# A change to a kernel

A Trainium2 kernel in raw Bass. Each change is traced through the code before it is run; then its result is given, and at the end why.

## The inputs

From the reference program:

~~~python
D_MODEL = 1024
BATCH = 1
SEQ = 512
DEPTH = 1
DEC_BATCH = 8
DEC_SEQ = 16
PAST_LEN = 1024
CHUNK = 64
GLA_BLOCK = 16
EPS = 1e-6
SSD_HEADS = 16
SSD_HEAD_DIM = 64
SSD_INNER = SSD_HEADS * SSD_HEAD_DIM
SSD_GROUPS = 2
SSD_STATE = 128
SSD_CONV = 4
SSD_CONV_DIM = SSD_INNER + 2 * SSD_GROUPS * SSD_STATE
GLA_HEADS = 4
GLA_DK = 128
GLA_DV = 256
GLA_RANK = 16
GLA_TAU = 16.0
ML_HEADS = 4
ML_DK = 256
ML_DV = 256
ML_INNER = ML_HEADS * ML_DV
FFN_HIDDEN = -(-8 * D_MODEL // (3 * 256)) * 256
IN_SPLITS = (SSD_INNER, SSD_CONV_DIM, SSD_HEADS,
             GLA_HEADS * GLA_DK, GLA_HEADS * GLA_DK, GLA_HEADS * GLA_DV,
             GLA_HEADS * GLA_DV, GLA_RANK,
             ML_HEADS * ML_DK, ML_HEADS * ML_DK, ML_INNER,
             ML_HEADS, ML_HEADS, ML_INNER,
             3 * D_MODEL)
IN_DIM = sum(IN_SPLITS)
kernel_name = 'gated_parallel_ssd_gla_mlstm_stream_step'
~~~

The reference program's inputs, by name, type and shape:

~~~text
x_prompt: float32 [1, 512, 1024]
x_sample: float32 [8, 16, 1024]
c_prompt: float32 [1, 1024]
c_sample: float32 [8, 1024]
state_ssd_conv: float32 [1, 8, 3, 1536]
state_ssd: float32 [1, 8, 16, 64, 128]
state_gla: float32 [1, 8, 4, 128, 256]
state_mlstm_c: float32 [1, 8, 4, 256, 256]
state_mlstm_n: float32 [1, 8, 4, 256]
state_mlstm_m: float32 [1, 8, 4]
w_ada: float32 [1, 1024, 6144]
b_ada: float32 [1, 6144]
g_pre_mix: float32 [1, 1024]
g_post_mix: float32 [1, 1024]
g_pre_ffn: float32 [1, 1024]
g_post_ffn: float32 [1, 1024]
w_in: float32 [1, 1024, 12840]
ssd_conv_w: float32 [1, 4, 1536]
ssd_conv_b: float32 [1, 1536]
ssd_dt_bias: float32 [1, 16]
ssd_a_log: float32 [1, 16]
ssd_d: float32 [1, 16]
ssd_norm: float32 [1, 1024]
gla_w_gate: float32 [1, 16, 512]
gla_b_gate: float32 [1, 512]
gla_norm: float32 [1, 1024]
ml_b_i: float32 [1, 4]
ml_b_f: float32 [1, 4]
ml_b_o: float32 [1, 1024]
ml_norm: float32 [1, 1024]
b_branch: float32 [1, 3072]
w_br_ssd: float32 [1, 1024, 1024]
w_br_gla: float32 [1, 1024, 1024]
w_br_ml: float32 [1, 1024, 1024]
w_out: float32 [1, 1024, 1024]
w_ffn_gate: float32 [1, 1024, 2816]
w_ffn_up: float32 [1, 1024, 2816]
w_ffn_down: float32 [1, 2816, 1024]
~~~

## The kernel

This version passes the check below. Parts that the changes do not touch are left out, as marked.

~~~python
from contextlib import ExitStack
import numpy as np
import concourse.bass as bass
from concourse import mybir
F32 = mybir.dt.float32
F32R = mybir.dt.float32r
ALU = mybir.AluOpType
ACT = mybir.ActivationFunctionType
AX = mybir.AxisListType.X
P = 128
D = 1024
KT = D // P
SEQ, DEC_B, DEC_S = 512, 8, 16
T = SEQ + DEC_B * DEC_S
# ... lines 15 to 17 left out
NSTREAM = 1 + DEC_B
# ... lines 19 to 23 left out
FF = 2816
EPS = 1e-6
NEG = -1e30
CB = 512
C_Z, C_XBC, C_DT = 0, 1024, 2560
# ... lines 29 to 95 left out
def adaln(nc, consts, c_all, w_ada, b_ada, mod):
    NCH = 6 * D // CB
    with ExitStack() as stack:
# ... lines 99 to 101 left out
        c_t = m.sb("c_t", [P, KT, NSTREAM])
        w = m.sb("w", [P, 3, KT, CB])
        bias = m.sb("bias", [NSTREAM, 6 * D])
        rows = m.sb("rows", [NSTREAM, 6 * D])
        ct_ps = m.ps("ct_ps", [P, KT, NSTREAM])
        acc = m.ps("acc", [P, 2, CB])
# ... lines 108 to 112 left out
        w_k = w_ada[0].rearrange("(k p) n -> p k n", p=P)
        with nc.Block() as block:
            @block.sync
            def _(sp):
# ... lines 117 to 119 left out
                for s in range(3):
                    sp.dma_start(w[:, s], w_k[:, :, s * CB:(s + 1) * CB]).then_inc(w_in[s], 16)
                with sp.Fori(0, NCH // 3 - 1) as i:
                    for s in range(3):
                        col = sp.snap(i * (3 * CB) + (3 + s) * CB)
                        sp.wait_ge(w_used, i * 3 + s + 1)
                        sp.dma_start(w[:, s], w_k[:, :, bass.ds(col, CB)]).then_inc(w_in[s], 16)
                sp.wait_ge(row_done, NCH + 2)
                sp.dma_start(mod, rows[:]).then_inc(stored, 16)
# ... lines 129 to 134 left out
            def _(pe):
                pe.wait_ge(silu_done, 1)
                for k in range(KT):
# ... lines 138 to 141 left out
                with pe.Fori(0, NCH // 6) as i:
                    for j in range(6):
# ... lines 144 to 146 left out
                        for k in range(KT):
                            last = nc.tensor.matmul(acc[0:NSTREAM, j % 2, :], c_t[:, k, :], w[:, s, k, :],
                                                    start=(k == 0), stop=(k == KT - 1))
                        last.then_inc(w_used, 1)
            @block.vector
            def _(dve):
# ... lines 153 to 156 left out
                with dve.Fori(0, NCH // 2) as i:
                    for j in range(2):
                        dve.wait_ge(w_used, i * 2 + j + 1)
                        at = bass.ds(i * (2 * CB) + j * CB, CB)
                        nc.vector.tensor_tensor(rows[:, at], acc[0:NSTREAM, j, :], bias[:, at],
                                                ALU.add).then_inc(row_done, 1)
def load_modulation(sp, dst, mod, part, sem, sample):
    src = mod[:, part * D:(part + 1) * D]
# ... lines 165 to 170 left out
def split_tile(nc, m, consts, act_hi, act_lo):
    tr = m.ps("tr", [P, 2, 4, P])
    tr_done, tr_hi, tr_lo = m.sem("tr_done"), m.sem("tr_hi"), m.sem("tr_lo")
    ident = consts("ident")
    def at(t, q):
        return slice(None), slice(4 * q, 4 * q + 4), slice(t * P, (t + 1) * P)
    def transpose(pe, n, rows):
        for q in range(2):
            pe.wait_ge(tr_lo, n * 2 + q + 1)
            for k in range(4):
                last = nc.tensor.transpose(tr[:, q, k, :], rows[:, (4 * q + k) * P:(4 * q + k + 1) * P], ident)
            last.then_inc(tr_done, 1)
    def hi(act, n, t):
        for q in range(2):
            act.wait_ge(tr_done, n * 2 + q + 1)
            nc.scalar.activation(act_hi[at(t, q)], tr[:, q], ACT.Copy).then_inc(tr_hi, 1)
    def lo(dve, n, t):
        for q in range(2):
            dve.wait_ge(tr_hi, n * 2 + q + 1)
# ... lines 190 to 196 stand in the diff
        squares = m.sb("squares", [P, D])
        stat = m.sb("stat", [P, 2, NT, 4])
        loaded = [m.sem("loaded0"), m.sem("loaded1")]
        stored = [m.sem("stored0"), m.sem("stored1")]
        mod_in = m.sem("mod_in")
        sum_done, mean_done, root_done = m.sem("sum_done"), m.sem("mean_done"), m.sem("root_done")
        x_free, y_done, h_done = m.sem("x_free"), m.sem("y_done"), m.sem("h_done")
        n_mod = 0
        if post is not None:
            gate_part, g_post, residual, dst = post
            res, y = m.sb("res", [P, 2, D]), m.sb("y", [P, 2, D])
            gate, gp = m.sb("gate", [P, 2, D]), m.sb("gp", [P, D])
            n_mod += 16 * (2 + DEC_B)
        if pre is not None:
            shift_part, scale_part, g_pre = pre
            h = m.sb("h", [P, 2, D])
            mods, gq = m.sb("mods", [P, 2, 2, D]), m.sb("gq", [P, D])
            transpose, hi, lo, tr_lo = split_tile(nc, m, consts, act_hi, act_lo)
            n_mod += 16 * (1 + 2 * (1 + DEC_B))
        steps = (post is not None) + (pre is not None)
        per_tile = 32 if post is not None else 16
        with nc.Block() as block:
            @block.sync
            def _(sp):
                def load(t):
                    if t >= 2:
                        sp.wait_ge(x_free, t - 1)
                    sp.dma_start(x[:, t % 2, :], source(t)).then_inc(loaded[t % 2], 16)
                    if post is not None:
                        sp.dma_start(res[:, t % 2, :], residual(t)).then_inc(loaded[t % 2], 16)
                load(0)
                if post is not None:
                    sp.dma_start(gp[:], rows_of(g_post, P)).then_inc(mod_in, 16)
                    for v in range(2):
                        load_modulation(sp, gate[:, v, :], mod, gate_part, mod_in, v == 1)
                if pre is not None:
                    sp.dma_start(gq[:], rows_of(g_pre, P)).then_inc(mod_in, 16)
                    for v in range(2):
                        for k, part in enumerate((shift_part, scale_part)):
                            load_modulation(sp, mods[:, v, k, :], mod, part, mod_in, v == 1)
                load(1)
                if st is not None:
                    st.load(sp, 0, 0, first)
                for t in range(NT):
                    if t + 2 < NT:
                        load(t + 2)
# ... lines 243 to 248 stand in the diff
            @block.scalar
            def _(act):
                def stats(n, k, src, t):
                    nc.scalar.activation(squares[:], src, ACT.Square, accum_out=stat[:, k, t, 0:1]
                                         ).then_inc(sum_done, 1)
                    act.wait_ge(mean_done, n + 1)
                    nc.scalar.activation(stat[:, k, t, 2:3], stat[:, k, t, 1:2], ACT.Sqrt).then_inc(root_done, 1)
                for t in range(NT):
                    act.wait_ge(loaded[t % 2], per_tile * (t // 2 + 1))
                    stats(steps * t, 0, x[:, t % 2, :], t)
                    if steps == 2:
                        act.wait_ge(y_done, t + 1)
# ... lines 261 to 270 stand in the diff
                    dve.drain().then_inc(tr_lo, 2)
                if st is not None:
                    dve.drain().then_inc(st.lo_done, 1)
                dve.wait_ge(mod_in, n_mod)
                for v in range(2):
                    if post is not None:
                        nc.vector.tensor_tensor(gate[:, v, :], gate[:, v, :], gp[:], ALU.mult)
                    if pre is not None:
                        nc.vector.scalar_tensor_tensor(mods[:, v, 1, :], mods[:, v, 1, :], 1.0, gq[:], ALU.add,
                                                       ALU.mult)
                dve.drain()
                def apply(n, k, dst, src, factor, addend, t, read=None):
                    dve.wait_ge(sum_done, n + 1)
                    nc.vector.tensor_scalar(stat[:, k, t, 1:2], stat[:, k, t, 0:1], 1.0 / D, EPS, ALU.mult,
                                            ALU.add).then_inc(mean_done, 1)
                    dve.wait_ge(root_done, n + 1)
                    nc.vector.reciprocal(stat[:, k, t, 3:4], stat[:, k, t, 2:3])
                    dve.drain()
                    nc.vector.scalar_tensor_tensor(dst, src, stat[:, k, t, 3:4], factor, ALU.mult, ALU.mult)
                    dve.drain()
                    return nc.vector.tensor_tensor(dst, dst, addend, ALU.add)
                for t in range(NT):
                    v, s = (0 if t < NPT else 1), t % 2
                    if post is not None:
                        if t >= 2:
                            dve.wait_ge(stored[s], 16 * (t // 2))
                        apply(steps * t, 0, y[:, s, :], x[:, s, :], gate[:, v, :], res[:, s, :], t
                              ).then_inc(y_done, 1)
                        dve.wait_ge(y_done, t + 1)
                        dve.drain().then_inc(x_free, 1)
                    if pre is not None:
                        if t >= 2:
                            dve.wait_ge(tr_lo, 2 * t)
                        n, k = (2 * t + 1, 1) if post is not None else (t, 0)
                        src = y[:, s, :] if post is not None else x[:, s, :]
                        apply(n, k, h[:, s, :], src, mods[:, v, 1, :], mods[:, v, 0, :], t).then_inc(h_done, 1)
                        if post is None:
# ... lines 308 to 317 stand in the diff
                    for t in range(NT):
                        pe.wait_ge(h_done, t + 1)
                        transpose(pe, t, h[:, t % 2, :])
class Stream:
    def __init__(self, nc, stack, tag, act_hi, act_lo):
        self.nc, self.act_hi, self.act_lo = nc, act_hi, act_lo
        m = self.m = Ctx(nc, stack, tag)
        self.extra = {}
        self.raw = m.sb("raw", [P, KT, CB])
        self.hi = m.sb("hi", [P, 2, KT, CB], F32R)
        self.lo = m.sb("lo", [P, 2, KT, CB], F32R)
        self.acc = m.ps("acc", [P, 2, CB])
        self.loaded, self.hi_done = m.sem("loaded"), m.sem("hi_done")
        self.lo_done = m.sem("lo_done")
        self.used = m.sem("used")
        self.acc_full = m.sem("acc_full")
        self.acc_read = m.sem("acc_read")
    def load(self, sp, n, s, pieces):
        if not (isinstance(n, int) and n == 0):
            sp.wait_ge(self.lo_done, snapped(sp, n + 1))
        for dst, src in pieces:
            sp.dma_start(dst, src).then_inc(self.loaded, 16)
    def split_hi(self, act, n, s, kt=KT):
        act.wait_ge(self.loaded, n * 32 + 32 + (self.extra.get(n, 0) if isinstance(n, int) else 0))
# ... lines 342 to 351 stand in the diff
        nc = self.nc
        ahi, alo = act or (self.act_hi, self.act_lo)
        n = len(kts)
        tok = slice(t * P, (t + 1) * P)
        for j, k in enumerate(kts):
            wl, wh = self.lo[:, s, k0 + k, c0:c0 + cols], self.hi[:, s, k0 + k, c0:c0 + cols]
            out = self.acc[:, u % 2, 0:cols]
            nc.tensor.matmul(out, ahi[:, k, tok], wl, start=(j == 0), stop=False)
            nc.tensor.matmul(out, alo[:, k, tok], wh, start=False, stop=False)
            last = nc.tensor.matmul(out, ahi[:, k, tok], wh, start=False, stop=(j == n - 1))
        last.then_inc(self.acc_full, 1)
    def unit_cm(self, pe, u, s, j, half):
        nc = self.nc
        tok = slice(half * HALF, (half + 1) * HALF)
        col = slice(j * P, (j + 1) * P)
        out = self.acc[:, u % 2, 0:HALF]
        for k in range(KT):
            nc.tensor.matmul(out, self.lo[:, s, k, col], self.act_hi[:, k, tok], start=(k == 0), stop=False)
            nc.tensor.matmul(out, self.hi[:, s, k, col], self.act_lo[:, k, tok], start=False, stop=False)
            last = nc.tensor.matmul(out, self.hi[:, s, k, col], self.act_hi[:, k, tok], start=False,
                                    stop=(k == KT - 1))
        last.then_inc(self.acc_full, 1)
def snapped(eng, value):
    return value if isinstance(value, int) else eng.snap(value)
def w_halves(st, w_k, col):
    h = KT // 2
    return [(st.raw[:, q * h:(q + 1) * h, :], w_k[:, q * h:(q + 1) * h, bass.ds(col, CB)]) for q in range(2)]
def paired(eng, n0, count, peel=0):
# ... lines 380 to 382 left out
    if pairs:
        with eng.Fori(0, pairs) as i:
# ... lines 385 to 388 left out
def in_projections(nc, st, w_in, bias_sources, pt, pm):
    segs = [("CM", "copy", C_XBC, R_XBC, 3), ("CM", "copy", C_GQ, R_GQ, 2), ("CM", "copy", C_MQ, R_MQ, 4),
            ("TM", "silu", C_Z, S_Z, 2), ("TM", "copy", C_GV, S_GV, 2), ("TM", "silu", C_GR, S_GR, 2),
            ("TM", "copy", C_MV, S_MV, 2), ("TM", "gate", C_MO, S_MO, 8)]
    w_k = w_in[0].rearrange("(k p) n -> p k n", p=P)
    NS = 5
    with ExitStack() as stack:
        m = Ctx(nc, stack, "ip_")
        tm_out = m.sb("tm_out", [P, NS, CB])
# ... lines 398 to 400 left out
        st.extra[sum(seg[4] for seg in segs)] = 16
        tm_stored = [m.sem("tm_stored%d" % s) for s in range(NS)]
        cm_stored = [m.sem("cm_stored%d" % s) for s in range(4)]
        def walk(eng, body):
            n0 = u0 = 0
            tm = cm = 0
            for seg in segs:
                kind, how, col, dst, count = seg
                per = 8 if kind == "CM" else 5
                for off, s in paired(eng, n0, count, peel=1 if seg is segs[-1] else 0):
                    body(seg, n0 + off, off, s, off * per + u0, off + (cm if kind == "CM" else tm),
                         (u0 + per * ((s - n0) % 2)) % 2)
                n0 += count
                u0 += per * count
                if kind == "CM":
                    cm += count
                else:
                    tm += count
            return n0, u0, tm, cm
        with nc.Block() as block:
            @block.sync
            def _(sp):
# ... lines 423 to 429 stand in the diff
                st.load(sp, n, n % 2, [(st.raw[:, :, d:d + w], w_k[:, :, c:c + w])
                                       for d, c, w in ((0, C_DT, 16), (16, C_GLR, 16), (32, C_MI, 8))])
            @block.scalar
            def _(act):
                for s in tm_stored + cm_stored:
                    act.drain().then_inc(s, 16)
                def body(seg, n, off, s, u, r, bank0):
                    kind, how, _, dst, _ = seg
                    st.split_hi(act, n + 1, 1 - s)
                    if kind == "CM":
                        for j in range(8):
                            row = snapped(act, off * CB + (dst + (j // 2) * P))
                            act.wait_ge(st.acc_full, u + j + 1)
                            act.wait_ge(cm_stored[j % 4], (r * 2 + j // 4) * 16 + 16)
                            nc.scalar.activation(cm_out[:, j % 4, :], st.acc[:, (bank0 + j) % 2, 0:HALF],
                                                 ACT.Copy).then_inc(st.acc_read, 1)
                            act.wait_ge(st.acc_read, u + j + 3)
                            act.dma_start(pt[bass.ds(row, P), (j % 2) * HALF:(j % 2 + 1) * HALF],
                                          cm_out[:, j % 4, :]).then_inc(cm_stored[j % 4], 16)
                        return
                    c = snapped(act, off * CB + dst)
                    for t in range(NT):
# ... lines 452 to 462 left out
                        act.dma_start(pm[t * P:(t + 1) * P, bass.ds(c, CB)], tm_out[:, t, :]
# ... lines 464 to 478 left out
            def _(dve):
                dve.wait_ge(bias_in, 32)
                def body(seg, n, off, s, u, r, bank0):
                    st.split_lo(dve, n + 1, 1 - s)
                    if seg[1] == "gate":
                        at = bass.ds(snapped(dve, off * CB), CB)
# ... lines 485 to 508 left out
def convolution(nc, consts, pt, conv_w, conv_b, history, cvt, xtm, out_prompt, out_sample):
# ... lines 510 to 512 left out
    with ExitStack() as stack:
# ... lines 514 to 535 left out
        with nc.Block() as block:
            @block.sync
            def _(sp):
# ... lines 539 to 541 left out
                with sp.Fori(0, NC // 2) as i:
# ... lines 543 to 555 left out
            def _(dve):
# ... lines 557 to 562 left out
                with dve.Fori(0, NC // 2) as i:
# ... lines 564 to 590 left out
            def _(act):
# ... lines 592 to 596 left out
                with act.Fori(0, NC // 2) as i:
# ... lines 598 to 614 left out
            def _(pe):
# ... lines 616 to 621 left out
                with pe.Fori(0, NC // 2) as i:
# ... lines 623 to 631 left out
def tiles(eng, tile):
    with eng.Fori(0, NPT) as i:
        tile(i, i + 1, False)
    tile(NPT, NPT + 1, True)
def stream_pairs(eng, body):
    with eng.Fori(0, DEC_B // 2) as i:
        for s in range(2):
            body(i, s)
def ssd(nc, consts, cvt, xtm, pm, dt_bias, a_log, d_skip, norm, state_in, state_prompt, state_sample, y_out):
    H, N, G = SSD_H, SSD_N, 2
    HG = H // G
    with ExitStack() as stack:
# ... lines 644 to 674 left out
        with nc.Block() as block:
            @block.sync
            def _(sp):
# ... lines 678 to 680 left out
                def tile(i, v, smp):
                    t0 = snapped(sp, i * P)
                    t0p = bass.ds(t0, P)
                    v, stores = snapped(sp, v), snapped(sp, i * 16 + 16)
# ... lines 685 to 689 left out
                    if smp:
                        for s in range(2):
                            sp.dma_start(s_in[:, s], state_rows[s]).then_inc(E("s_in%d" % s), 16)
                        with sp.Fori(0, DEC_B // 2 - 1) as j:
# ... lines 694 to 759 left out
            def _(dve):
# ... lines 761 to 764 left out
                def tile(i, v, smp):
# ... lines 766 to 780 left out
                    nc.vector.tensor_tensor(sm[:, TA, :], ps_a[:, H:2 * H], sm[:, AC, :], ALU.subtract
                                            ).then_inc(E("tail"), 1)
                    for g in range(G):
                        dve.wait_ge(E("dexp"), i * 4 + 2 * g + 2)
                        dve.wait_ge(E("scores"), v)
                        part = w[:, g * HG:(g + 1) * HG, :]
                        nc.vector.tensor_tensor(part, part, over(ps_s[:, g * P:(g + 1) * P], 1, HG), ALU.mult
# ... lines 788 to 819 left out
                    for g in range(G):
                        nc.vector.tensor_tensor(y[:, g * 512:(g + 1) * 512].rearrange("p (h q) -> p h q", h=HG),
                                                ps_i[:, g, :].rearrange("p (h q) -> p h q", h=HG),
                                                over(sm[:, EA, g * HG:(g + 1) * HG], 2, SSD_P), ALU.mult)
# ... lines 824 to 852 left out
            def _(pe):
# ... lines 854 to 856 left out
                def tile(i, v, smp):
# ... lines 858 to 879 left out
                    for g in range(G):
                        pe.wait_ge(E("w"), i * 2 + g + 1)
                        for h in range(g * HG, (g + 1) * HG):
                            nc.tensor.matmul(ps_y[:, g, (h % HG) * SSD_P:(h % HG + 1) * SSD_P], w[:, h, :],
# ... lines 884 to 931 left out
def gla(nc, consts, pt, pm, w_gate, b_gate, norm, state_in, state_prompt, state_sample, y_out):
# ... lines 933 to 937 left out
    with ExitStack() as stack:
# ... lines 939 to 951 left out
        qg, kt = m.sb("qg", [P, H, P]), m.sb("kt", [P, H, P])
# ... lines 953 to 974 left out
        with nc.Block() as block:
            @block.sync
            def _(sp):
                sp.dma_start(nrm[:], rows_of(norm, P)).then_inc(E("par_in"), 16)
                sp.dma_start(gb[:], rows_of(b_gate, P)).then_inc(E("par_in"), 16)
                sp.dma_start(gw[:], w_gate).then_inc(E("par_in"), 16)
                def tile(i, vv, smp):
                    tok = bass.ds(snapped(sp, i * P), P)
                    vv = snapped(sp, vv)
# ... lines 984 to 988 left out
                    if smp:
# ... lines 990 to 992 left out
                        with sp.Fori(0, DEC_B // 2 - 1) as j:
# ... lines 994 to 1048 left out
            def _(dve):
# ... lines 1050 to 1053 left out
                def tile(i, vv, smp):
# ... lines 1055 to 1063 left out
                    nc.vector.scalar_tensor_tensor(la[:], la[:], 0.0, la_abs[:], ALU.min, ALU.subtract)
# ... lines 1065 to 1070 left out
                    def arg(j):
                        if j < n_l:
# ... lines 1073 to 1075 left out
                            nc.vector.tensor_tensor(e[:, :, 0, :], r, b[:, :, 0, :], ALU.subtract)
                            nc.vector.tensor_tensor(e[:, :, 1, :], b[:, :, 1, :], r, ALU.subtract)
                        elif j == n_l:
                            nc.vector.tensor_copy(ex[:, j % 2], bc[:])
                        else:
                            end, w = ends(smp)
                            e = flat(ex[:, j % 2]).rearrange("p (n w) -> p n w", w=w)
                            nc.vector.tensor_tensor(e, end, flat(bc[:]).rearrange("p (n w) -> p n w", w=w),
                                                    ALU.subtract)
                        dve.drain().then_inc(E("arg"), 1)
                    def factor(j):
# ... lines 1087 to 1098 left out
                        else:
                            nc.vector.tensor_tensor(kt[:], ex[:, j % 2], qk[:, 1], ALU.mult
                                                    ).then_inc(E("kt"), 1)
# ... lines 1102 to 1161 left out
            def _(pe):
# ... lines 1163 to 1165 left out
                def tile(i, vv, smp):
# ... lines 1167 to 1192 left out
                    pe.wait_ge(E("kt"), vv)
                    for h in range(H):
                        last = nc.tensor.transpose(ps_a[:, h * P:(h + 1) * P], kt[:, h, :], ident)
# ... lines 1196 to 1231 left out
def mlstm(nc, consts, pt, pm, b_i, b_f, norm, c_in, n_in, m_in, out_prompt, out_sample, y_out):
    H, V, K = ML_H, ML_V, ML_K
    V1 = V + 1
    U, G, F, MT, MI, WI, EM, WT, DC, DEN, REC = range(11)
    with ExitStack() as stack:
# ... lines 1237 to 1272 left out
        with nc.Block() as block:
            @block.sync
            def _(sp):
# ... lines 1276 to 1280 left out
                def tile(i, vv, smp):
                    tok = bass.ds(snapped(sp, i * P), P)
                    vv = snapped(sp, vv)
# ... lines 1284 to 1289 left out
                    if smp:
                        c_half(sp, 0)
                        with sp.Fori(0, DEC_B - 1) as j:
# ... lines 1293 to 1304 left out
            def _(act):
                act.drain().then_inc(E("y_out"), 16)
                act.drain().then_inc(E("c_out"), 16)
                def tile(i, vv, smp):
# ... lines 1309 to 1327 left out
                    if smp:
# ... lines 1329 to 1345 left out
                        with act.Fori(0, DEC_B) as b:
# ... lines 1347 to 1370 left out
            def _(dve):
# ... lines 1372 to 1376 left out
                def tile(i, vv, smp):
# ... lines 1378 to 1382 left out
                    nc.vector.scalar_tensor_tensor(gt[:, H:2 * H], gt[:, H:2 * H], 0.0, gt2[:, 2, :], ALU.min,
                                                   ALU.subtract).then_inc(E("lf"), 1)
# ... lines 1385 to 1388 left out
                    nc.vector.tensor_tensor(sm[:, U, :], gt[:, 0:H], fm[:, 0, :], ALU.subtract
# ... lines 1390 to 1396 left out
                    nc.vector.tensor_tensor(sm[:, WI, :], sm[:, MI, :], sm[:, G, :], ALU.subtract)
# ... lines 1398 to 1402 left out
                    nc.vector.tensor_tensor(gt2[:, 2, :], gt2[:, 0, :], gt2[:, 1, :], ALU.subtract)
# ... lines 1404 to 1417 left out
                    if smp:
# ... lines 1419 to 1434 left out
                        with dve.Fori(0, DEC_B) as b:
# ... lines 1436 to 1493 left out
            def _(pe):
                pe.drain().then_inc(E("inter"), 1)
                pe.wait_ge(E("par_in"), 80)
                def tile(i, vv, smp):
# ... lines 1498 to 1585 left out
                    with pe.Fori(0, DEC_B) as b:
# ... lines 1587 to 1616 left out
def merge_branches(nc, consts, st, act_hi, act_lo, ys, weights, gates, sink):
    NB = 3
    g_t = gates.rearrange("(t p) n -> p t n", p=P)
    with ExitStack() as stack:
        m = Ctx(nc, stack, "mb_")
        y = m.sb("y", [P, 2, D])
        gate = m.sb("gate", [P, 2, NT, CB])
        merged = m.sb("merged", [P, NT, D])
        product = m.sb("product", [P, 2, CB])
        out = m.sb("out", [P, 2, CB])
        transpose, hi, lo, tr_lo = split_tile(nc, m, consts, act_hi, act_lo)
# ... lines 1628 to 1632 left out
        with nc.Block() as block:
            @block.sync
            def _(sp):
# ... lines 1636 to 1639 left out
                def load_w(i, c):
                    st.load(sp, i * 2 + c, c, w_halves(st, weights[i].rearrange("(k p) n -> p k n", p=P), c * CB))
                def load_gate(i, c):
                    if i > 0:
                        sp.wait_ge(merge_done, i * 2 * NT + (c - 1) * NT)
                    col = i * D + c * CB
                    sp.dma_start(gate[:, c], g_t[:, :, col:col + CB]).then_inc(gate_in[c], 16)
# ... lines 1647 to 1666 left out
            def _(act):
                for s in stored:
                    act.drain().then_inc(s, 16)
                st.split_hi(act, 0, 0)
                for t in range(NT - 1):
                    hi(act, t, t)
                def product_steps(i):
                    st.split_hi(act, i * 2 + 1, 1)
                    hi(act, i * NT + NT - 1, NT - 1)
                    st.split_hi(act, i * 2 + 2, 0)
                    for t in range(NT - 1):
                        hi(act, i * NT + NT + t, t)
                with act.Fori(0, NB) as i:
                    product_steps(i)
                st.split_hi(act, 2 * NB + 1, 1)
                hi(act, NB * NT + NT - 1, NT - 1)
                for c in range(2):
                    for t in range(NT):
# ... lines 1685 to 1691 left out
                        act.dma_start(sink(t)[:, c * CB:(c + 1) * CB], out[:, n % 2, :]).then_inc(stored[n % 2], 16)
# ... lines 1693 to 1695 left out
            def _(dve):
                dve.drain().then_inc(tr_lo, 2)
                dve.drain().then_inc(st.lo_done, 1)
                nc.vector.memset(merged[:], 0.0)
                st.split_lo(dve, 0, 0)
                for t in range(NT - 1):
                    lo(dve, t, t)
                def merge(i, c, t):
# ... lines 1704 to 1708 left out
                    part = merged[:, t, c * CB:(c + 1) * CB]
# ... lines 1710 to 1713 left out
                with dve.Fori(0, NB) as i:
                    merge(i, 0, 0)
                    st.split_lo(dve, i * 2 + 1, 1)
                    merge(i, 0, 1)
                    lo(dve, i * NT + NT - 1, NT - 1)
# ... lines 1719 to 1721 left out
                    st.split_lo(dve, i * 2 + 2, 0)
                    for t in range(1, NT):
                        merge(i, 1, t)
                        lo(dve, i * NT + NT + t - 1, t - 1)
                st.split_lo(dve, 2 * NB + 1, 1)
                lo(dve, NB * NT + NT - 1, NT - 1)
            @block.tensor
            def _(pe):
# ... lines 1730 to 1752 left out
                with pe.Fori(0, NB - 1) as i:
# ... lines 1754 to 1759 left out
HG = 256
def gu_pieces(st, w_gate, w_up, c):
    return [(st.raw[:, :, j * HG:(j + 1) * HG], w.rearrange("(k p) n -> p k n", p=P)[:, :, bass.ds(c, HG)])
            for j, w in enumerate((w_gate, w_up))]
def ffn(nc, st, w_gate, w_up, w_down, act_hi, act_lo, sink):
    NG = FF // HG
    with ExitStack() as stack:
        m = Ctx(nc, stack, "ff_")
        total = m.sb("total", [P, NT, D])
        sg = m.sb("sg", [P, 2, HALF])
        f = m.sb("f", [P, 2, HALF])
        f_hi = m.sb("f_hi", [P, 2, 2, T], F32R)
        f_lo = m.sb("f_lo", [P, 2, 2, T], F32R)
        ps_g, ps_u = m.ps("ps_g", [P, 2, CB]), m.ps("ps_u", [P, 2, CB])
        gu_full, silu_done, f_done = m.sem("gu_full"), m.sem("silu_done"), m.sem("f_done")
        fh_done, fl_done = m.sem("fh_done"), m.sem("fl_done")
        dn_full, dn_read, stored = m.sem("dn_full"), m.sem("dn_read"), m.sem("stored")
        def steps(eng, gu, dn):
            gu(0, 0, 0, 0)
            with eng.Fori(0, (NG - 1) // 2) as r:
                gu(r * 4 + 1, 1, r * 2 + 1, 1)
                dn(r * 4 + 2, 0, r * 2, 0)
                gu(r * 4 + 3, 1, r * 2 + 2, 0)
                dn(r * 4 + 4, 0, r * 2 + 1, 1)
            dn(2 * NG - 1, 1, NG - 1, 0)
        def down(ap, s):
            return ap[:, s, 0:4].rearrange("p (k c) n -> p k (c n)", k=2)
# ... lines 1787 to 1800 stand in the diff
                sp.wait_ge(stored, 16 * NT)
            @block.scalar
            def _(act):
                def gu(n, s, i, b):
                    st.split_hi(act, n + 1, 1 - s, 4 if s == 1 else KT)
                    for q in range(4):
                        act.wait_ge(gu_full, i * 8 + 2 * q + 1)
                        act.wait_ge(fl_done, i * 4 + q + 1)
                        nc.scalar.activation(sg[:, q % 2, :], ps_g[:, q % 2, 0:HALF], ACT.Silu
                                             ).then_inc(silu_done, 1)
                        act.wait_ge(f_done, i * 4 + q + 1)
                        act.wait_ge(dn_full, i * 10 - 9 if not isinstance(i, int) else 1)
                        nc.scalar.activation(f_hi[:, b, q // 2, (q % 2) * HALF:(q % 2 + 1) * HALF],
                                             f[:, q % 2, :], ACT.Copy).then_inc(fh_done, 1)
                def dn(n, s, i, b):
                    if not isinstance(n, int):
                        st.split_hi(act, n + 1, 1 - s)
                steps(act, gu, dn)
            @block.vector
            def _(dve):
                dve.drain().then_inc(fl_done, 2)
                nc.vector.memset(total[:], 0.0)
                def gu(n, s, i, b):
                    st.split_lo(dve, n + 1, 1 - s, 4 if s == 1 else KT)
                    for q in range(4):
                        dve.wait_ge(silu_done, i * 4 + q + 1)
                        dve.wait_ge(gu_full, i * 8 + 2 * q + 2)
                        nc.vector.tensor_tensor(f[:, q % 2, :], ps_u[:, q % 2, 0:HALF], sg[:, q % 2, :], ALU.mult
                                                ).then_inc(f_done, 1)
                        dve.wait_ge(fh_done, i * 4 + q + 1)
                        at = (slice(None), b, q // 2, slice((q % 2) * HALF, (q % 2 + 1) * HALF))
# ... lines 1832 to 1840 stand in the diff
                steps(dve, gu, dn)
            @block.tensor
            def _(pe):
                pe.drain().then_inc(st.used, 2)
                pe.drain().then_inc(dn_read, 2)
                pe.drain().then_inc(dn_full, 1)
                def gu(n, s, i, b):
                    st.split_ready(pe, n)
                    for q in range(4):
                        tok = slice((q % 2) * HALF, (q % 2 + 1) * HALF)
                        pe.wait_ge(fl_done, i * 4 + q + 1)
                        for ps, c in ((ps_g, 0), (ps_u, HG)):
                            col = slice(c + (q // 2) * P, c + (q // 2 + 1) * P)
                            out = ps[:, q % 2, 0:HALF]
                            for k in range(KT):
                                nc.tensor.matmul(out, st.lo[:, s, k, col], act_hi[:, k, tok], start=(k == 0),
                                                 stop=False)
                                nc.tensor.matmul(out, st.hi[:, s, k, col], act_lo[:, k, tok], start=False,
                                                 stop=False)
                                last = nc.tensor.matmul(out, st.hi[:, s, k, col], act_hi[:, k, tok], start=False,
                                                        stop=(k == KT - 1))
                            last.then_inc(gu_full, 1)
                    pe.drain().then_inc(st.used, 1)
                def dn(n, s, i, b):
                    st.split_ready(pe, n)
                    pe.wait_ge(fl_done, i * 4 + 4 + 2)
                    hi, lo = down(st.hi, s), down(st.lo, s)
                    for j in range(10):
                        pe.wait_ge(dn_read, i * 10 + j + 1)
                        tok = slice((j // 2) * P, (j // 2 + 1) * P)
                        col = slice((j % 2) * CB, (j % 2 + 1) * CB)
                        out = st.acc[:, j % 2, :]
                        for k in range(2):
                            nc.tensor.matmul(out, f_hi[:, b, k, tok], lo[:, k, col], start=(k == 0), stop=False)
                            nc.tensor.matmul(out, f_lo[:, b, k, tok], hi[:, k, col], start=False, stop=False)
                            last = nc.tensor.matmul(out, f_hi[:, b, k, tok], hi[:, k, col], start=False,
                                                    stop=(k == 1))
                        last.then_inc(dn_full, 1)
                    pe.drain().then_inc(st.used, 1)
                steps(pe, gu, dn)
def build(nc, a, outs):
    with ExitStack() as stack:
        g = Ctx(nc, stack, "")
        scratch = lambda name, shape: nc.dram_tensor(name, shape, F32, kind="Internal").ap()
        mod = scratch("mod", [NSTREAM, 6 * D])
        rows_a, rows_b = scratch("rows_a", [T, D]), scratch("rows_b", [T, D])
        pt, pm = scratch("pt", [R_ALL, T]), scratch("pm", [T, S_ALL])
        table = g.sb("table", [P, CONST_ALL])
        act_hi, act_lo = g.sb("act_hi", [P, KT, T], F32R), g.sb("act_lo", [P, KT, T], F32R)
        def consts(name):
            at, w = CONST_AT[name]
            return table[:, at:at + w]
        table_in = g.sem("table_in")
        with nc.Block() as block:
            @block.sync
            def _(sp):
                sp.dma_start(table[:], a["table"]).then_inc(table_in, 16)
                sp.wait_ge(table_in, 16)
        def x_rows(t):
            return a["x_prompt"][0, t * P:(t + 1) * P, :] if t < NPT else \
                a["x_sample"].rearrange("b s d -> (b s) d")
        adaln(nc, consts, (a["c_prompt"], a["c_sample"]), a["w_ada"], a["b_ada"], mod)
        row = lambda ap: lambda t: ap[t * P:(t + 1) * P, :]
        with ExitStack() as products:
# ... lines 1905 to 1910 stand in the diff
        convolution(nc, consts, pt, a["ssd_conv_w"][0], a["ssd_conv_b"], a["state_ssd_conv"][0], cvt, xtm,
                    outs[2][0, 0], outs[8][0])
        ys = scratch("ys", [3, T, D])
        ssd(nc, consts, cvt, xtm, pm, a["ssd_dt_bias"][0], a["ssd_a_log"][0], a["ssd_d"][0], a["ssd_norm"][0],
            a["state_ssd"][0], outs[3][0, 0], outs[9][0], ys[0])
        gla(nc, consts, pt, pm, a["gla_w_gate"][0], a["gla_b_gate"][0], a["gla_norm"][0], a["state_gla"][0],
            outs[4][0, 0], outs[10][0], ys[1])
        mlstm(nc, consts, pt, pm, a["ml_b_i"][0], a["ml_b_f"][0], a["ml_norm"][0], a["state_mlstm_c"][0],
              a["state_mlstm_n"][0], a["state_mlstm_m"][0], [o[0, 0] for o in outs[5:8]],
              [o[0] for o in outs[11:14]], ys[2])
        with ExitStack() as products:
            st = Stream(nc, products, "mg_", act_hi, act_lo)
            merge_branches(nc, consts, st, act_hi, act_lo, ys, [a[w][0] for w in ("w_br_ssd", "w_br_gla", "w_br_ml", "w_out")],
                           pm[:, S_BR:S_SMALL], row(rows_a))
        x1 = scratch("x1", [T, D])
# ... lines 1926 to 1932 stand in the diff
            return outs[0][0, t * P:(t + 1) * P, :] if t < NPT else outs[1].rearrange("b s d -> (b s) d")
        norm_block(nc, consts, "n4_", mod, None, None, row(rows_b), post=(5, a["g_post_ffn"][0], row(x1), y_rows))
_INS = ["x_prompt", "x_sample", "c_prompt", "c_sample", "state_ssd_conv", "state_ssd", "state_gla",
        "state_mlstm_c", "state_mlstm_n", "state_mlstm_m", "w_ada", "b_ada", "g_pre_mix", "g_post_mix",
        "g_pre_ffn", "g_post_ffn", "w_in", "ssd_conv_w", "ssd_conv_b", "ssd_dt_bias", "ssd_a_log", "ssd_d",
        "ssd_norm", "gla_w_gate", "gla_b_gate", "gla_norm", "ml_b_i", "ml_b_f", "ml_b_o", "ml_norm",
        "b_branch", "w_br_ssd", "w_br_gla", "w_br_ml", "w_out", "w_ffn_gate", "w_ffn_up", "w_ffn_down"]
_STATES = [(HIST, XBC), (SSD_H, SSD_P, SSD_N), (GLA_H, GLA_K, GLA_V), (ML_H, ML_V, ML_K), (ML_H, ML_K), (ML_H,)]
_OUTS = [(1, SEQ, D), (DEC_B, DEC_S, D)] + [(1, 1) + s for s in _STATES] + [(1, DEC_B) + s for s in _STATES]
def kernel(**inputs):
    import concourse.bacc as bacc
    from concourse.bass_utils import run_bass_kernel_spmd
    nc = bacc.Bacc("TRN2", target_bir_lowering=False, num_devices=1)
    arrays, args = {}, {}
    for name in _INS:
        arrays["in_" + name] = np.ascontiguousarray(inputs[name])
        args[name] = nc.dram_tensor("in_" + name, arrays["in_" + name].shape, F32, kind="ExternalInput").ap()
    arrays["in_table"] = constant_table()
# ... lines 1951 to 1955 left out
~~~

## The check

Each version is built for the chip and then run in the instruction-level simulator with its race detector on. The run must end, and the outputs must be finite and agree with the reference within bounds. A version can fail by a data race, a semaphore race, a deadlock, NaN or inf, wrong values, a read of memory that it has not written, or a refusal by the build. The simulator fills memory that was never written with NaN and refuses most reads of bytes that still belong to an earlier tile.

## Change 1, to the kernel above

~~~diff
--- before.py
+++ after.py
@@ -190,7 +190,8 @@
             nc.vector.tensor_tensor(act_lo[at(t, q)], tr[:, q], act_hi[at(t, q)].bitcast(F32), ALU.subtract
                                     ).then_inc(tr_lo, 1)
     return transpose, hi, lo, tr_lo
-def norm_block(nc, consts, tag, mod, act_hi, act_lo, source, st=None, first=None, post=None, pre=None):
+def norm_block(nc, consts, tag, mod, act_hi, act_lo, source, st=None, first=None, second=None, post=None,
+               pre=None):
     with ExitStack() as stack:
         m = Ctx(nc, stack, tag)
         x = m.sb("x", [P, 2, D])
@@ -243,6 +244,8 @@
                     if post is not None:
                         sp.wait_ge(y_done, t + 1)
                         sp.dma_start(dst(t), y[:, t % 2, :]).then_inc(stored[t % 2], 16)
+                if st is not None:
+                    st.load(sp, 1, 1, second)
                 if post is not None:
                     for s in range(2):
                         sp.wait_ge(stored[s], 16 * ((NT + 1 - s) // 2))
@@ -261,10 +264,10 @@
                         stats(2 * t + 1, 1, y[:, t % 2, :], t)
                     if pre is not None and t >= 1:
                         hi(act, t - 1, t - 1)
+                    if st is not None and t == 2:
+                        st.split_hi(act, 0, 0)
                 if pre is not None:
                     hi(act, NT - 1, NT - 1)
-                if st is not None:
-                    st.split_hi(act, 0, 0)
             @block.vector
             def _(dve):
                 if pre is not None:
@@ -308,10 +311,10 @@
                             dve.drain().then_inc(x_free, 1)
                         if t >= 1:
                             lo(dve, t - 1, t - 1)
+                    if st is not None and t == 3:
+                        st.split_lo(dve, 0, 0)
                 if pre is not None:
                     lo(dve, NT - 1, NT - 1)
-                if st is not None:
-                    st.split_lo(dve, 0, 0)
             if pre is not None:
                 @block.tensor
                 def _(pe):
@@ -342,10 +345,12 @@
         if not (isinstance(n, int) and n == 0):
             act.wait_ge(self.used, n + 1)
         self.nc.scalar.activation(self.hi[:, s, 0:kt], self.raw[:, 0:kt], ACT.Copy).then_inc(self.hi_done, 1)
-    def split_lo(self, dve, n, s, kt=KT):
+    def split_lo(self, dve, n, s, kt=KT, k0=0, last=True):
         dve.wait_ge(self.hi_done, n + 1)
-        self.nc.vector.tensor_tensor(self.lo[:, s, 0:kt], self.raw[:, 0:kt],
-                                     self.hi[:, s, 0:kt].bitcast(F32), ALU.subtract).then_inc(self.lo_done, 1)
+        ins = self.nc.vector.tensor_tensor(self.lo[:, s, k0:kt], self.raw[:, k0:kt],
+                                           self.hi[:, s, k0:kt].bitcast(F32), ALU.subtract)
+        if last:
+            ins.then_inc(self.lo_done, 1)
     def split_ready(self, pe, n):
         pe.wait_ge(self.lo_done, n + 2)
     def unit_tm(self, pe, u, s, t, cols=CB, kts=range(KT), act=None, k0=0, c0=0):
@@ -423,7 +428,7 @@
                 sp.dma_start(bias[:, 0:D], rows_of(bias_sources[0], P)).then_inc(bias_in, 16)
                 sp.dma_start(bias[:, D:4 * D], rows_of(bias_sources[1], P)).then_inc(bias_in, 16)
                 def load(seg, n, off, s, *_):
-                    if not (isinstance(n, int) and n == 0):
+                    if not (isinstance(n, int) and n <= 1):
                         col = snapped(sp, off * CB + seg[2])
                         st.load(sp, n, s, w_halves(st, w_k, col))
                 n, *_ = walk(sp, load)
@@ -1787,14 +1792,21 @@
         with nc.Block() as block:
             @block.sync
             def _(sp):
-                def gu(n, s, i, b):
-                    if not (isinstance(n, int) and n == 0):
-                        st.load(sp, n, s, gu_pieces(st, w_gate, w_up, snapped(sp, i * HG)))
-                def dn(n, s, i, b):
+                def gu(n, s, i):
+                    st.load(sp, n, s, gu_pieces(st, w_gate, w_up, snapped(sp, i * HG)))
+                def dn(n, s, i):
                     c0, c1 = snapped(sp, i * HG), snapped(sp, i * HG + P)
                     dst = st.raw[:, 0:4].rearrange("p (k c) n -> p k (c n)", k=2)
                     st.load(sp, n, s, [(dst[:, k, :], w_down[bass.ds(c, P), :]) for k, c in ((0, c0), (1, c1))])
-                steps(sp, gu, dn)
+                with sp.Fori(0, NG // 2 - 1) as r:
+                    dn(r * 4 + 2, 0, r * 2)
+                    gu(r * 4 + 3, 1, r * 2 + 2)
+                    dn(r * 4 + 4, 0, r * 2 + 1)
+                    gu(r * 4 + 5, 1, r * 2 + 3)
+                dn(2 * NG - 4, 0, NG - 3)
+                gu(2 * NG - 3, 1, NG - 1)
+                dn(2 * NG - 2, 0, NG - 2)
+                dn(2 * NG - 1, 1, NG - 1)
                 sp.wait_ge(dn_read, 10 * NG + 2)
                 for t in range(NT):
                     sp.dma_start(sink(t), total[:, t, :]).then_inc(stored, 16)
@@ -1832,9 +1844,11 @@
                         nc.vector.tensor_tensor(f_lo[at], f[:, q % 2, :], f_hi[at].bitcast(F32), ALU.subtract
                                                 ).then_inc(fl_done, 1)
                 def dn(n, s, i, b):
-                    if not isinstance(n, int):
-                        st.split_lo(dve, n + 1, 1 - s)
                     for j in range(10):
+                        if not isinstance(n, int) and j in (3, 6):
+                            h = KT // 2
+                            st.split_lo(dve, n + 1, 1 - s, kt=h if j == 3 else KT, k0=0 if j == 3 else h,
+                                        last=(j == 6))
                         dve.wait_ge(dn_full, i * 10 + j + 2)
                         part = total[:, j // 2, (j % 2) * CB:(j % 2 + 1) * CB]
                         nc.vector.tensor_tensor(part, part, st.acc[:, j % 2, :], ALU.add).then_inc(dn_read, 1)
@@ -1905,6 +1919,7 @@
             st = Stream(nc, products, "in_", act_hi, act_lo)
             w_k = a["w_in"][0].rearrange("(k p) n -> p k n", p=P)
             norm_block(nc, consts, "n1_", mod, act_hi, act_lo, x_rows, st, w_halves(st, w_k, C_XBC),
+                       w_halves(st, w_k, C_XBC + CB),
                        pre=(0, 1, a["g_pre_mix"][0]))
             in_projections(nc, st, a["w_in"], (a["ml_b_o"][0], a["b_branch"][0]), pt, pm)
         cvt, xtm = scratch("cvt", [XBC, T]), scratch("xtm", [T, XBC])
@@ -1926,7 +1941,7 @@
         with ExitStack() as products:
             st = Stream(nc, products, "fs_", act_hi, act_lo)
             norm_block(nc, consts, "n2_", mod, act_hi, act_lo, row(rows_a), st,
-                       gu_pieces(st, a["w_ffn_gate"][0], a["w_ffn_up"][0], 0),
+                       *(gu_pieces(st, a["w_ffn_gate"][0], a["w_ffn_up"][0], c) for c in (0, HG)),
                        post=(2, a["g_post_mix"][0], x_rows, row(x1)), pre=(3, 4, a["g_pre_ffn"][0]))
             ffn(nc, st, a["w_ffn_gate"][0], a["w_ffn_up"][0], a["w_ffn_down"][0], act_hi, act_lo, row(rows_b))
         def y_rows(t):
~~~

### Trace

1. The diff in order.
   - `norm_block` gains the argument `second`.
   - Its sync stream adds `st.load(sp, 1, 1, second)` after the tile loop (`raw`, `loaded`, `lo_done`).
   - ACT moves `split_hi(0)` to the end of t == 2, and DVE moves `split_lo(0)` to the end of t == 3.
   - `split_lo` gains `k0` and `last`.
   - `in_projections` skips its load for int n <= 1.
   - The sync stream of `ffn` is written out by hand, without gu 0 and gu 1.
   - DVE `dn` cuts the full split in two, at j = 3 and j = 6.
   - Both `norm_block` calls with a stream pass a second list of pieces.

2. Do the arguments bind correctly? The first call passes two lists from `w_halves`, at 1024 and 1536. The load for n = 1 used to compute `off * CB + seg[2]` = 512 + 1024 = 1536, the same column. The second call unpacks a generator over c = 0 and c = 256 into `first` and `second`. Module-level `HG` is 256 and gu i = 1 used column 256. The n4 call passes `post` by keyword, so `second` does not catch it. These bind correctly.

3. Does the earlier split in `norm_block` form a cycle? NT is 5.
   - ACT at t = 2 runs its statistics, then `hi(act, 1, 1)`, then `split_hi(0)`, which waits for `loaded` >= 32. Both DMAs are issued before the sync tile loop, so nothing in that loop is needed.
   - DVE at t = 2 needs `tr_hi` of tile 1, which precedes the split on ACT.
   - At t = 3 DVE needs `sum_done`, which ACT posts after its split, then `hi` of tile 2, then `hi_done` >= 1, already posted.
   - At t = 4 both carry on.
   
   With `post`, the statistics take two steps and y_done >= 3 at t = 2 comes from DVE's first apply. No edge points backward.

4. The new load waits for `lo_done` >= 2. The opening drain gives 1 and `split_lo(0)` gives 2 at t = 3. The sync stream gets there after its last x load and, with `post`, after y_done = 5. Neither needs load 1. `raw` is therefore overwritten only after DVE has read piece 0, and DVE itself waited for ACT's read through `hi_done`. The WAR hazard is closed by `sp.wait_ge(self.lo_done, ...)`.

5. The two DMAs of load 1 may still be in flight when the block ends. Who consumes them? `split_hi(act, 1, ...)` in the next block waits for `loaded` >= 64, and `raw` belongs to the Stream, which outlives `norm_block`. Two loads sharing `loaded` could let a wait pass early, as the Trainium skill's DMA page warns for transfers in flight together. Load 1 is issued only after load 0 was consumed, and load 2 waits for `lo_done` >= 3, after load 1 was consumed. The 32-unit groups never overlap.

6. Does `in_projections` skip n = 1? That needs `n` to be a Python int at n = 1. The first segment has count 3 and n0 = 0. Lines 380 to 382 and 385 to 388 of `paired` are left out, so whether n = 1 is yielded as an int or inside a `Fori` does not show. The old test already required n = 0 to be an int, otherwise piece 0 would have been loaded twice. A segment of three fully unrolled satisfies both tests; one in which n = 0 is an int and n = 1 is an expression of the loop register would satisfy only the old one and would load piece 1 twice, pushing `loaded` 32 ahead. The printed lines do not show the second form. This stays the residual risk.

7. The `ffn` sync order, NG = 11. `steps` gives gu0; then per r: gu(4r+1, i=2r+1), dn(4r+2, i=2r), gu(4r+3, i=2r+2), dn(4r+4, i=2r+1), for r = 0..4; then dn(21, i=10).
   - New loop, r = 0: dn2 i0, gu3 i2, dn4 i1, gu5 i3.
   - Middle trip r = 2: dn10 i4, gu11 i6, dn12 i5, gu13 i7.
   - Last trip r = 3: dn14 i6, gu15 i8, dn16 i7, gu17 i9.
   - Tail: dn18 i8, gu19 i10, dn20 i9, dn21 i10.
   
   The old r = 4 is gu17 i9, dn18 i8, gu19 i10, dn20 i9. Every number from 2 to 21 occurs once, with the same i. Columns reach 10*256+256 = 2816 = FF, in bounds. The wait for load 2 is `lo_done` >= 3, supplied by `split_lo(1)` in gu(0).

8. Who supplies piece 1 in `ffn`? ACT gu(0) calls `split_hi(1)`, waiting for `loaded` >= 64 from step 4 and `used` >= 2 from PE's opening drain. The first split is the full KT, matching a gate/up piece.

9. The split halves. At j = 3 the call is `kt=4, k0=0, last=False`, covering 0:4; at j = 6 it is `kt=8, k0=4, last=True`, covering 4:8. `lo_done` rises once per piece, so `split_ready`'s n + 2 keeps its meaning. The condition `not isinstance(n, int)` excludes only dn(21). For dn(20) inside the loop the next piece is 21, whose 4:8 half of `raw` still holds gu19 bytes. Those are initialised and `down` reads only 0:4. Operands are SBUF views of one partition range, the inputs fp32 and the output `F32R`, legal for DVE.

10. Is the first half covered by the second half's increment? PE waits for `lo_done`, which only the second instruction posts. The PSUM page of the Trainium skill gives VectorE a strict FIFO queue, and its VectorE page says a following op does not start until the pipe empties. There the same-engine warning concerns a DVE reader; here PE is the reader, behind a completion increment. Between the halves also stand three adds, each behind a `dn_full` wait. The same holds for the next load overwriting `raw[:, 0:4]`. A data race does not follow.

11. Can the later split deadlock? Take dn(2), i = 0. DVE consumes j = 0, 1, 2, then waits for `hi_done` >= 4. ACT's `split_hi(3)` needs `loaded` >= 128 and `used` >= 4, that is steps 0 and 1 finished on PE. Load 3 needs `lo_done` >= 4, which `split_lo(2)` in gu(1) posted. None needs dn(2) to progress. Meanwhile `dn_read` is 2 + 3 = 5, so PE may run to j = 4 and then pauses; DVE resumes and frees it. ACT's later wait in gu(3), i = 2, is `dn_full` >= 11: 1 plus the ten of dn(2), and it stands after `split_hi(3)` in ACT's order. The last case, dn(20), needs `hi_done` >= 22, from `split_hi(21)`, with load 21 behind `lo_done` >= 22 from `split_lo(20)` in gu(19). It closes.

12. Slot reuse: at dn(n) with s = 0 the halves write `lo` slot 1, last read by step n - 1. ACT's `used` >= n + 2 precedes `hi_done`, and DVE waits for that in each half. PE reads slot 0 meanwhile. PSUM banks of `acc` keep their `dn_full`/`dn_read` handshake, since each add still waits for `i * 10 + j + 2`.

13. Weighing: all counts agree and no cycle or unordered access was found. The riskiest new access is the load of piece 1 into the single `raw` buffer across a block boundary, closed by `lo_done` >= 2 before and `loaded` >= 64 after. What remains is the int test in step 6, which hangs on unprinted lines. The forecast is a pass.

Verdict before the run: it passes the check (chance of passing: 86 in 100).

### Result

The version passed the check.

## Why change 1 passed

A near version failed with a data race:

~~~text
RaceCondition: Single-core race (core 0)
WRITE(fs_raw) without proper synchronization with prior op READ(fs_raw) which is Activation instruction #933, but this WRITE is only synchronized with Activation instructions through #932. The current op is SDMA packets on HWDGE queue of SP (qSPDynamicHW) engines 0,1,2,3,4,5,6,7,8,9,10,11,12,13,14,15 (#347 on engine 0).
Prior Instruction I-9805 : ACT Activation wait:S[fs_used]>=2 out=[dt.float32r@fs_hi_set+4096:[[8192, 128], [1, 4096]]] in=[dt.float32@fs_raw_set:[[4096, 128], [1, 4096]], 0, 1, 0] func=ActivationFunctionType.Copy  update:S[fs_hi_done]++1
[cut]
~~~

From that version to this one:

~~~diff
--- before.py
+++ after.py
@@ -1793,12 +1793,19 @@
             @block.sync
             def _(sp):
-                def gu(n, s, i, b):
-                    if not isinstance(n, int):
-                        st.load(sp, n, s, gu_pieces(st, w_gate, w_up, snapped(sp, i * HG)))
-                def dn(n, s, i, b):
+                def gu(n, s, i):
+                    st.load(sp, n, s, gu_pieces(st, w_gate, w_up, snapped(sp, i * HG)))
+                def dn(n, s, i):
                     c0, c1 = snapped(sp, i * HG), snapped(sp, i * HG + P)
                     dst = st.raw[:, 0:4].rearrange("p (k c) n -> p k (c n)", k=2)
                     st.load(sp, n, s, [(dst[:, k, :], w_down[bass.ds(c, P), :]) for k, c in ((0, c0), (1, c1))])
-                steps(sp, gu, dn)
+                with sp.Fori(0, NG // 2 - 1) as r:
+                    dn(r * 4 + 2, 0, r * 2)
+                    gu(r * 4 + 3, 1, r * 2 + 2)
+                    dn(r * 4 + 4, 0, r * 2 + 1)
+                    gu(r * 4 + 5, 1, r * 2 + 3)
+                dn(2 * NG - 4, 0, NG - 3)
+                gu(2 * NG - 3, 1, NG - 1)
+                dn(2 * NG - 2, 0, NG - 2)
+                dn(2 * NG - 1, 1, NG - 1)
                 sp.wait_ge(dn_read, 10 * NG + 2)
                 for t in range(NT):
~~~

The easiest break was loading piece 1 twice. `norm_block` now issues `st.load(sp, 1, 1, second)`, so `ffn` must not issue it again. Here the sync loop starts at `dn(r * 4 + 2, 0, r * 2)`; gu 0 and gu 1 are absent, and numbers 2 to 21 each occur once.

The near version kept `steps(sp, gu, dn)` and skipped a load only when `n` was a Python int. That skips gu 0. In `gu(r * 4 + 1, 1, r * 2 + 1, 1)`, however, `n` is an expression of the loop register, so at r = 0 piece 1 was loaded a second time. Its wait, `lo_done` >= 2, was already met by the opening drain and split 0, so it did not wait for the split of piece 1.

The message names that pair: an SP-queue write of `fs_raw` against the Activation with `wait:S[fs_used]>=2`, output at `fs_hi_set+4096`. This is `split_hi` with n = 1 and slot 1.

The deciding rule comes from the code and the message: `raw` has one copy, and load n + 1 is safe only behind `lo_done` for piece n. With one load per number, load 2 waits for `lo_done` >= 3, which `split_lo` of piece 1 posts after ACT's read.

On a chip. No chip run of this version is shown, and a pass in the simulator leaves that open.

The trace in hindsight. The forecast was right. Step 7, with steps 4 and 8, decided it: loads 2 to 21 once each, piece 1 supplied by `norm_block`, load 2 behind `lo_done` >= 3.
Step 10 is false in "a following op does not start until the pipe empties": the Trainium skill's VectorE page adds that "A next op that is not held starts earlier" and that DRAIN is no visibility fence. The FIFO order and three adds between the halves are correctly counted.
Step 6 rested on the left-out lines of `paired`; it asked the right question, whether n = 1 is an int. The pass settles, for the simulator, that `in_projections` does not race through a second load of piece 1.

To carry over. When a preload moves into an earlier block, enumerate the later block's loads by number for the first loop trip: a skip test on Python ints does not skip a load whose number comes from a loop register.
